# A change to a kernel

A Trainium2 kernel in Tile. Each change is traced through the code before it is run; then its result is given, and at the end why.

## The inputs

From the reference program:

~~~python
D_MODEL = 2048
BATCH = 1
SEQ = 256
DEPTH = 1
HEAD_DIM = 64
N_HEADS_TOTAL = D_MODEL // HEAD_DIM
MIX_WIDTH = N_HEADS_TOTAL * HEAD_DIM
N_NSA_HEADS = N_HEADS_TOTAL // 2
N_FOX_HEADS = N_HEADS_TOTAL - N_NSA_HEADS
NSA_GQA = 4
N_NSA_KV = N_NSA_HEADS // NSA_GQA
CMP_BLOCK = 32
CMP_STRIDE = 16
CMP_HIDDEN = 2 * HEAD_DIM
SLC_BLOCK = 64
SLC_TOP_N = 16
WINDOW = 512
Q_BLOCK = 128
SLC_Q_BLOCK = 64
REL_BUCKETS = 32
REL_MAX_DIST = 128
N_GROUPS = 4
EXPERTS_PER_GROUP = 8
N_EXPERTS = N_GROUPS * EXPERTS_PER_GROUP
EXPERT_TOP_K = 2
EXPERT_FF = D_MODEL // 4
NORM_EPS = 1e-6
NEG_INF = -1e30
FORCE_BONUS = 1e4
NSA_Q_COLS = N_NSA_HEADS * HEAD_DIM
NSA_KV_COLS = N_NSA_KV * HEAD_DIM
NSA_GATE_COLS = N_NSA_HEADS * 3
FOX_COLS = N_FOX_HEADS * HEAD_DIM
IN_SPLIT_SIZES = (NSA_Q_COLS,) + (NSA_KV_COLS,) * 6 + (NSA_GATE_COLS, FOX_COLS, FOX_COLS, FOX_COLS, N_FOX_HEADS)
IN_COLS = sum(IN_SPLIT_SIZES)
kernel_name = 'hybrid_nsa_fox_hmoe'
~~~

The reference program's inputs, by name, type and shape:

~~~text
x: float32 [1, 256, 2048]
attn_norm_w: float32 [1, 2048]
w_in: float32 [1, 2048, 5696]
cmp_pe_k: float32 [1, 32, 64]
cmp_pe_v: float32 [1, 32, 64]
cmp_k_w1: float32 [1, 2048, 128]
cmp_k_w2: float32 [1, 128, 64]
cmp_v_w1: float32 [1, 2048, 128]
cmp_v_w2: float32 [1, 128, 64]
rel_bias_table: float32 [32, 16]
fox_forget_b: float32 [1, 16]
nsa_out_norm_w: float32 [1, 1024]
fox_out_norm_w: float32 [1, 1024]
w_out: float32 [1, 2048, 2048]
ffn_norm_w: float32 [1, 2048]
router_group_w: float32 [1, 2048, 4]
router_group_b: float32 [1, 4]
router_expert_w: float32 [1, 2048, 32]
router_expert_b: float32 [1, 32]
expert_w_gate: float32 [1, 32, 2048, 512]
expert_w_up: float32 [1, 32, 2048, 512]
expert_w_down: float32 [1, 32, 512, 2048]
final_norm_w: float32 [2048]
~~~

## The kernel

This version passes the check below. Parts that the changes do not touch are left out, as marked.

~~~python
import math
from collections import deque
from contextlib import ExitStack
import numpy as np
import concourse.bass as bass
import concourse.tile as tile
from concourse import mybir
from concourse._compat import with_exitstack
F32 = mybir.dt.float32
F32R = mybir.dt.float32r
I32 = mybir.dt.int32
BF16 = mybir.dt.bfloat16
AF = mybir.ActivationFunctionType
ALU = mybir.AluOpType
AX = mybir.AxisListType
PSUM = bass.MemoryType.PSUM
DRAM = bass.MemoryType.DRAM
P = 128
T = 256
D = 2048
EPS = 1e-6
NEG = -1e30
NBLK = 15
OHW = 544
CAP = 64
NM4 = 8
SLOTS = ["s0"] + [f"a{i}" for i in range(11)] + ["x0", "x2", "r0", "r1", "r2", "x1", "x3", "c0", "c1", "c2"]
NS = len(SLOTS)
TEMP = (15, 19, 20, 21)
PERM = [i for i in range(NS) if i not in TEMP]
DMA_AHEAD = 3
LAST = ((0, 512), (512, 512), (1024, 256), (1280, 256), (1536, 256), (1792, 128), (1920, 128))
C_Q, C_KC, C_KS, C_KW, C_G, C_FQ, C_FK, C_FV, C_FF = (
    0, 1024, 1536, 2048, 2560, 2608, 3632, 4656, 5680)
K_ID, K_IO, K_KEEP = 0, 128, 192
# ... lines 36 to 61 left out
def tile_kernel(ctx: ExitStack, tc: tile.TileContext, a: dict, out):
    nc = tc.nc
    pe, act, dve, pool, sp = nc.tensor, nc.scalar, nc.vector, nc.gpsimd, nc.sync
    w_in, w_out = a["w_in"], a["w_out"]
    cp = ctx.enter_context(tc.tile_pool(name="cp", bufs=1))
    drp = ctx.enter_context(tc.tile_pool(name="drp", bufs=1, space=DRAM))
# ... lines 68 to 70 left out
    psb = ps_st.enter_context(tc.tile_pool(name="psb", bufs=4, space=PSUM))
    psa = ps_st.enter_context(tc.tile_pool(name="psa", bufs=3, space=PSUM))
    def bank(name, tag="b"):
        if tag == "o":
            return psa.tile([P, 512], F32, tag="o", name=name, bufs=1)
        return (psb if tag == "b" else psa).tile([P, 512], F32, tag=tag, name=name)
    big = ctx.enter_context(tc.tile_pool(name="big", bufs=1, reuse_waits="tile"))
    fs_st, rt_st = ExitStack(), ExitStack()
    fs = fs_st.enter_context(tc.tile_pool(name="fs", bufs=1))
    wr = fs.tile([P, 16, 36], F32, name="wr")
    rb = fs.tile([P, 36], F32, name="rb")
    with tc.using_default_side("right"):
        fp = rt_st.enter_context(tc.tile_pool(name="fp", bufs=1))
        wk = rt_st.enter_context(tc.tile_pool(name="wk", bufs=2))
        ap_q = rt_st.enter_context(tc.tile_pool(name="ap_q", bufs=2))
    def m4(name, shape=(P, 4, T), dt=F32):
        return ap_q.tile(list(shape), dt, tag="m4", name=name, bufs=NM4)
    def mm(o, l, r, start, stop):
        pe.matmul(o, l, r, start=start, stop=stop, skip_group_check=True)
    xs = cp.tile([P, 2, D], F32, name="xs")
    cst = cp.tile([P, K_KEEP], F32, name="cst")
    csf = fs.tile([P, K_W - K_KEEP], F32, name="csf")
    sp.dma_start(cst, a["cst"][:, 0:K_KEEP])
    def x_load(c0, c1):
        for t in range(2):
            sp.dma_start(xs[:, t, c0:c1], a["x"][t * P:(t + 1) * P, c0:c1])
    vec_in = fp.tile([P, P], F32, name="vec_in")
    for r0, nm, n in ((0, "attn_norm_w", 16), (16, "nsa_out_norm_w", 8), (24, "fox_out_norm_w", 8),
                      (32, "cmp_pe_k", 16), (48, "cmp_pe_v", 16)):
        act.dma_start(vec_in[r0:r0 + n, :], a[nm].rearrange("(k p) -> k p", p=P))
    def const(c0, n):
        return csf[:, c0 - K_KEEP:c0 - K_KEEP + n]
    ident = cst[:, K_ID:K_ID + P]
    ones = const(K_U + P - 1, 1)
    lt = fs.tile([P, P], BF16, name="lt")
    onesb = fs.tile([P, P], BF16, name="onesb")
    pool.memset(onesb, 1.0)
    neg_half = cp.tile([P, 1], F32, name="neg_half")
    pool.memset(neg_half, -0.5)
    onesq = fs.tile([P, P], F32, name="onesq")
    pool.memset(onesq, 1.0)
    def rstd_of(dst, ssq, n, name):
        k = ssq.shape[1]
        v = cp.tile([P, k], F32, tag=f"rstd{k}", name=name, bufs=2)
        dve.tensor_scalar(v, ssq, 1.0 / n, EPS, ALU.mult, ALU.add)
        pool.tensor_tensor(dst, v, neg_half.broadcast_to([P, k]), ALU.pow)
    items = []
    raws, halves = {}, {}
    def stream_dma(i, part=None):
        if i >= len(items):
            return
        nm, src, _, _, jump = items[i]
        if not part:
            raws[i] = big.tile([P, 4, 512], F32, tag=f"r{i % 3}", name=f"raw_{nm}")
        dst, src = raws[i], src.rearrange("(k p) n -> p k n", p=P)
        if jump:
            for q in range(2):
                sp.dma_start(dst[:, :, 256 * q:256 * q + 256], src[:, :, jump * q:jump * q + 256])
        elif part is not None:
            sp.dma_start(dst[:, 2 * part:2 * part + 2, :], src[:, 2 * part:2 * part + 2, :])
        else:
            sp.dma_start(dst, src)
    def stream_conv(h):
        i, hf = divmod(h, 2)
        if i >= len(items):
            return
        nm = items[i][0]
        cv = big.tile([P, 2, 2, 512], F32R, tag=f"c{h % 3}", name=f"cv_{nm}_{hf}")
        hi, lo = cv[:, 0], cv[:, 1]
        r = raws[i][:, 2 * hf:2 * hf + 2, :]
        act.activation(hi, r, AF.Copy)
        dve.tensor_tensor(lo, r, hi.bitcast(F32), ALU.subtract)
        halves[h] = (hi, lo)
    misc = deque()
    units = deque()
    ob = {}
    def attn_pipe():
        prev = None
        while True:
            ob["idle"] = prev is None and not units
            u = units.popleft() if units else None
            if u is not None:
                u.a()
# ... lines 154 to 163 left out
    def background():
        while misc:
            try:
                next(misc[0])
                break
            except StopIteration:
                misc.popleft()
        next(pipe)
    def run_items(lo_i, hi_i, after=None):
        for i in range(lo_i, hi_i):
            _, _, chunk, post, _ = items[i]
            stream_dma(i + DMA_AHEAD)
            for kk in range(4):
                h = 2 * i + kk // 2
                if kk % 2 == 0:
                    stream_conv(h + 2)
                hi, lo = halves[h]
                chunk(kk, hi[:, kk % 2, :], lo[:, kk % 2, :])
                background()
            if post is not None:
                post()
            if after is not None:
                after(i)
    xhl = [big.tile([P, 8, T], F32R, tag=f"x{i}", name=f"xhl{i}") for i in range(4)]
    def xh(k):
        return xhl[k // 8][:, k % 8, :]
    def xl(k):
        return xhl[2 + k // 8][:, k % 8, :]
    oraw = fp.tile([P, 16, T], F32, name="oraw")
    ssx = cp.tile([P, 2, 2], F32, name="ssx")
    rsx = cp.tile([P, 2], F32, name="rsx")
    sx = cp.tile([P, 2], F32, name="sx")
    rsb = fp.tile([P, T], F32, name="rsb")
    def square(t, n):
        ns = slice(n * 1024, (n + 1) * 1024)
        act.activation(oraw[:, 0:4, :].rearrange("p a b -> p (a b)"), xs[:, t, ns], AF.Square,
                       accum_out=ssx[:, t, n:n + 1])
    def x_rstd():
        dve.tensor_tensor(sx, ssx[:, :, 0], ssx[:, :, 1], ALU.add)
        rstd_of(rsx, sx, D, "vx")
    def x_rows():
        for t in range(2):
            dve.tensor_scalar(oraw[:, 4, t * P:(t + 1) * P], ident, rsx[:, t:t + 1], None, ALU.mult)
        yield
        yield
        brs = bank("brs", "s")
        mm(brs[:, :T], onesq, oraw[:, 4, :], True, True)
        act.copy(rsb, brs[:, :T])
    vec = cp.tile([P, 64], F32, name="vec")
    pv = bank("pv", "s")
    pe.transpose(pv[:, :64], vec_in[0:64, :], ident[:64, :64])
    act.copy(vec, pv[:, :64])
    w_attn, w_nsa, w_fox, pek, pev = vec[:, 0:16], vec[:, 16:24], vec[:, 24:32], vec[:, 32:48], vec[:, 48:64]
    def x_chunk(k):
        b = bank(f"xt{k}", "s")
        for t in range(2):
            pe.transpose(b[:, t * P:(t + 1) * P], xs[:, t, k * P:(k + 1) * P], ident)
        act.activation(xh(k), b[:, :T], AF.Copy, scale=w_attn[:, k:k + 1])
        dve.scalar_tensor_tensor(xl(k), b[:, :T], w_attn[:, k:k + 1], xh(k).bitcast(F32),
                                 ALU.mult, ALU.subtract)
    def t_mm(ps, col0, k, hi, lo, first):
        st = first and k == 0
        cs = slice(col0, col0 + P)
        mm(ps, hi[:, cs], xh(k), st, False)
        mm(ps, hi[:, cs], xl(k), False, False)
        mm(ps, lo[:, cs], xh(k), False, k == 15)
    def n_mm(ps, t, col0, n, k, hi, lo, first):
        st = first and k == 0
        tk = slice(t * P, (t + 1) * P)
        cs = slice(col0, col0 + n)
        mm(ps, xh(k)[:, tk], hi[:, cs], st, False)
        mm(ps, xh(k)[:, tk], lo[:, cs], False, False)
        mm(ps, xl(k)[:, tk], hi[:, cs], False, k == 15)
    def project(col, kind, name, post, jump=0):
        b = []
        def chunk(kg, kk, hi, lo):
            k = kg * 4 + kk
            if not b:
                b.extend(bank(f"{name}_ps{i}") for i in range(2))
            if kind == "T":
                for ct in range(4):
                    t_mm(b[ct // 2][:, (ct % 2) * T:(ct % 2) * T + T], ct * P, k, hi, lo, ct % 2 == 0)
            else:
                for ct in range(2):
                    t_mm(b[0][:, ct * T:ct * T + T], ct * P, k, hi, lo, ct == 0)
                for t in range(2):
                    n_mm(b[1][:, t * 256:t * 256 + 256], t, 256, 256, k, hi, lo, t == 0)
        for kg in range(4):
            items.append((f"{name}{kg}", w_in[kg * 512:(kg + 1) * 512, col:col + jump + (256 if jump else 512)],
                          lambda kk, hi, lo, kg=kg: chunk(kg, kk, hi, lo),
                          (lambda: post(b)) if kg == 3 else None, jump))
    kc2 = []
    def row_scale(dst, src, f=None, s0=0):
        n, c, w = src.shape
        r = rsb[0:n, s0:s0 + w].unsqueeze(1).broadcast_to([n, c, w])
        if f is None:
            dve.tensor_tensor(dst, src, r, ALU.mult)
        else:
            dve.scalar_tensor_tensor(dst, src, f, r, ALU.mult, ALU.mult)
    def post_kcv(b):
        kc2.extend(m4(f"kc2_{i}") for i in range(2))
        misc.append(evac_kcv(b))
        misc.append(gates())
        misc.append(compress())
# ... lines 268 to 280 left out
    gate = fp.tile([P, 2, 48], F32, name="gate")
    nc_dr = drp.tile([16, T], F32, name="nc_dr")
    rv_dr = drp.tile([16, 384], F32, name="rv_dr")
    fbb = fp.tile([P, 16], F32, name="fbb")
    oh = fp.tile([P, OHW], F32, name="oh")
    tab = fp.tile([P, 64], F32, name="tab")
    pool.memset(tab, 0.0)
    cb = fp.tile([P, 2, 8, 2, 16], F32, name="cb")
    w2 = fp.tile([P, 2, 2, 64], F32, name="w2")
    w64 = m4("w64", (P, 16, 64))
    def early_loads():
        sp.dma_start(w64[:, :, 0:48], w_in[:, C_G:C_G + 48].rearrange("(k p) n -> p k n", p=P))
        sp.dma_start(w64[:, :, 48:64], w_in[:, C_FF:C_FF + 16].rearrange("(k p) n -> p k n", p=P))
        sp.dma_start(oh, a["oh"])
        for j in range(4):
            sp.dma_start(tab[32 * j:32 * j + 32, 16 * j:16 * j + 16], a["rel_bias_table"])
        sp.dma_start(fbb, a["fox_forget_b"].rearrange("(o h) -> o h", o=1).broadcast_to([P, 16]))
        for i, nm in enumerate("kv"):
            for r in range(2):
                sp.dma_start(w2[:, i, r, :], a[f"cmp_{nm}_w2"])
    def w1_loads():
        for i, nm in enumerate("kv"):
            w1 = oraw[:, 8 * i:8 * i + 8, :].rearrange("p a b -> p (a b)").rearrange("p (l h) -> p l h", l=16)
            sp.dma_start(w1, a[f"cmp_{nm}_w1"].rearrange("(l q) h -> q l h", q=P))
            w1s.append(w1)
# ... lines 306 to 308 left out
    def gates():
        w1_loads()
        bgt = bank("bgt", "o")
        for k in range(16):
            mm(bgt[:64, :T], w64h[:, k, :], xh(k), k == 0, False)
# ... lines 314 to 327 left out
        z = fp.tile([P, 2, 16], F32, name="z")
        nz = fp.tile([P, 2, 16], F32, name="nz")
# ... lines 330 to 371 left out
    kcd = fp.tile([P, 4, 2, 16], F32, name="kcd")
    pool.memset(kcd, 0.0)
    vcbd = []
    def compress():
# ... lines 376 to 391 left out
        sg = wk.tile([P, P], F32, tag="pr", name="sg", bufs=4)
# ... lines 393 to 401 left out
        hk = wk.tile([P, 64], F32, tag="pr", name="hk", bufs=4)
        dve.tensor_copy(hk, bt[:, 0:64])
        hv = wk.tile([P, 4, 4, 16], F32, tag="pr", name="hv", bufs=4)
# ... lines 405 to 424 left out
    def post_kv(b, br):
        kt = m4(f"kT{br}")
        for gp in range(2):
            src = b[0][64 * gp:64 * gp + 64, :].rearrange("p (c t) -> p c t", c=2)
            row_scale(kt[0:64, gp::2, :], src)
            act.copy(kt[64:128, gp::2, :], kt[0:64, gp::2, :])
        vt = fp.tile([P, 2, T], F32, name=f"vN{br}")
        for t in range(2):
            act.activation(vt[:, t, :], b[1][:, t * 256:t * 256 + 256], AF.Copy, scale=rsx[:, t:t + 1])
        kT[br], vN[br] = kt, vt
    sq = fp.tile([P, 2, T], F32, name="sq")
    class Unit:
        def __init__(self, name, q, k, bias, v, gmul, first, last, pair):
            self.__dict__.update(locals())
        def a(self):
            name = self.name
            bias = self.bias()
            st = wk.tile([P, 2, 2], F32, tag="st", name=f"st_{name}", bufs=3)
            sm = wk.tile([P, 2, 2], F32, tag="sm", name=f"sm_{name}", bufs=3)
# ... lines 444 to 451 left out
            for h in range(2):
                pr = wk.tile([P, 384], F32, tag="pr", name=f"pr_{name}_{h}", bufs=4)
# ... lines 454 to 459 left out
            for h in range(2):
                dve.tensor_scalar(sm[:, h], sm[:, h], 1e-30, None, ALU.max)
                dve.reciprocal(sm[:, h], sm[:, h])
                if self.gmul is not None:
# ... lines 464 to 466 left out
        def b(self):
            self.t = []
            for h in range(2):
                pr = self.p[h]
                tp = bank(f"t_{self.name}_{h}", "s")
                pe.transpose(tp[:, P:2 * P], pr[:, 0:P], ident)
                pe.transpose(tp[:, 2 * P:3 * P], pr[:, P:2 * P], ident)
                pe.transpose(tp[:, 0:P], pr[:, 2 * P:3 * P], ident)
                pT = wk.tile([P, 384], F32, tag="pT", name=f"pT_{self.name}_{h}", bufs=4)
                (act.copy if h else dve.tensor_copy)(pT, tp[:, 0:384])
                self.t.append(pT)
        def c(self):
            pr = self.pair
            if self.first:
                pr["o"] = bank(f"o{pr['i']}", "o")
            oT = pr["o"]
            hp = [slice(0, 64), slice(64, 128)]
            nsa = pr["i"] < 8
            for h in range(2):
                mm(oT[hp[h], 0:T], self.v[h][0], self.t[h][:, 0:T], self.first, False)
            for h in range(2):
                mm(oT[hp[h], P:T], self.v[h][1], self.t[h][:, T:T + P], False, self.last and not nsa)
            if self.last:
                i = pr["i"]
                if nsa:
                    G, j = divmod(i, 4)
                    mm(oT[:, :T], vcbd[0][:, G, j, :], pTc[G], False, True)
                act.copy(oraw[:, i, :], oT[:, :T])
                part = i // 8
                if i % 8 == 0:
                    pool.tensor_tensor(sq[:, part, :], oraw[:, i, :], oraw[:, i, :], ALU.mult)
                else:
                    s2 = wk.tile([P, T], F32, tag="s2", name=f"s2_{i}", bufs=1)
                    pool.tensor_tensor(s2, oraw[:, i, :], oraw[:, i, :], ALU.mult)
                    pool.tensor_tensor(sq[:, part, :], sq[:, part, :], s2, ALU.add)
    def evac_q(b, name):
        q = m4(name)
        for i in range(2):
            row_scale(q[:, 2 * i:2 * i + 2, :], b[i].rearrange("p (c t) -> p c t", c=2), 0.125)
        return q
# ... lines 507 to 509 left out
    def compressed(G, q):
        csc = bank(f"csc{G}", "s")
        for t in range(2):
            for r in range(4):
                o0 = (t * 4 + r) * 32
                mm(csc[:, o0:o0 + 32], q[:, r, t * P:(t + 1) * P],
                   kcd[:, 2 * G + r // 2].rearrange("p h c -> p (h c)"), t == 0 and r == 0, True)
        yield
        scs = wk.tile([P, 16, 16], F32, tag="scs", name=f"scs{G}", bufs=1)
        mx = wk.tile([P, 16], F32, tag="mx", name=f"mx{G}", bufs=1)
        ss = wk.tile([P, 16], F32, tag="ss", name=f"ss{G}", bufs=1)
        pcm = wk.tile([P, 2, P], F32, tag="pcm", name=f"pcm{G}", bufs=1)
        pool.memset(pcm, 0.0)
        scv = scs[:, :, 0:NBLK]
        for t in range(2):
            dve.tensor_tensor(scv[:, 8 * t:8 * t + 8],
                              csc[:, P * t:P * t + P].rearrange("p (u c) -> p u c", c=16)[:, :, 0:NBLK],
                              cb[:, t, 4 * G:4 * G + 4].rearrange("p r h c -> p (r h) c")[:, :, 0:NBLK], ALU.add)
        dve.tensor_reduce(mx, scv, AX.X, ALU.max)
        dve.tensor_scalar(mx, mx, -1e29, None, ALU.max)
        dve.tensor_tensor(scv, scv, mx.unsqueeze(2).broadcast_to([P, 16, NBLK]), ALU.subtract)
        yield
        act.activation(scv, scv, AF.Exp)
        yield
        dve.tensor_reduce(ss, scv, AX.X, ALU.add)
        dve.tensor_scalar(ss, ss, 1e-30, None, ALU.max)
        dve.reciprocal(ss, ss)
        dve.tensor_tensor(ss.rearrange("p (t h) -> p t h", t=2), ss.rearrange("p (t h) -> p t h", t=2),
# ... lines 538 to 540 left out
        for _ in range(4):
            yield
        bpt = bank(f"bpt{G}", "s")
        for t in range(2):
            pe.transpose(bpt[:, t * P:(t + 1) * P], pcm[:, t], ident)
        pt = fp.tile([P, T], F32, name=f"pTc{G}")
        act.copy(pt, bpt[:, :T])
        pTc[G] = pt
        yield
    def nsa_bias(g):
        if g not in biases:
            bias = ap_q.tile([P, 4, T], F32, tag="m6", name=f"bias{g}", bufs=2)
            act.dma_start(bias, bass.AP(tensor=rv_dr.tensor, offset=rv_dr.offset + 4 * g * 384,
                                        ap=[[1, P], [384, 4], [1, T]]))
            biases[g] = bias
        return biases[g]
    def post_q(b, G):
        q = evac_q(b, f"q{G}")
        misc.append(compressed(G, q))
        for j in range(4):
# ... lines 561 to 564 left out
            def bias_of(g=g, hs=hs, nxt=j % 2 == 1):
                bi = nsa_bias(g)
                if nxt:
                    nsa_bias(g + 1) if g < 3 else fox_bias(0)
                return [(bi[:, hh, P - 1::-1], bi[:, hh, T - 1::-1]) for hh in hs]
            for br in range(2):
# ... lines 571 to 573 left out
    def fox_bias(p):
        if ("f", p) not in biases:
            fb = ap_q.tile([P, 4, 3, P], F32, tag="m6", name=f"fb{p}", bufs=2)
            act.dma_start(fb[:, :, 0:2, :].rearrange("p h a b -> p h (a b)"),
                          bass.AP(tensor=nc_dr.tensor, offset=nc_dr.offset + 2 * p * T,
                                  ap=[[0, P], [T, 4], [1, T]]))
            cm = const(K_CM, P).unsqueeze(1).broadcast_to([P, 4, P])
            pool.tensor_tensor(fb[:, :, 2, :], fb[:, :, 0, :], cm, ALU.add)
            pool.tensor_tensor(fb[:, :, 1, :], fb[:, :, 1, :], cm, ALU.add)
            biases["f", p] = fb
        return biases["f", p]
    fx = {}
    def post_fkv(b, G, hf):
# ... lines 587 to 591 left out
        for j in range(2):
# ... lines 593 to 595 left out
            def bias_of(p=p, hs=hs, nxt=j == 1):
                fb = fox_bias(p - p % 2)
                if nxt and p < 7:
                    fox_bias(p + 1)
                return [(fb[:, hh, 2, :], fb[:, hh, 0:2, :].rearrange("p a b -> p (a b)")) for hh in hs]
            units.append(Unit(f"f{p}", q[:, 2 * hf + j, :], [kv[64 * h:64 * h + 64, j, :] for h in range(2)], bias_of,
                              [[kv[:, 2 + t, 64 * (2 * j + h):64 * (2 * j + h) + 64] for t in range(2)]
                               for h in range(2)],
                              None, True, True, pair))
    project(C_KC, "T", "kcv", post_kcv)
    project(C_KS, "TN", "kvs", lambda b: post_kv(b, 0))
# ... lines 607 to 615 left out
    rso = cp.tile([P, 4], F32, name="rso")
    ssh = cp.tile([P, 2, 4], F32, name="ssh")
    fw = cp.tile([P, 16], F32, name="fw")
    def router_loads():
        sp.dma_start(fw.rearrange("p (j i) -> p j i", j=4), a["ffn_norm_w"].rearrange("(j p i) -> p j i", p=P, i=4))
        for nm, c0, n in (("group", 0, 4), ("expert", 4, 32)):
            st = m4(f"wr_{nm}", (P, 4, 4, n))
            sp.dma_start(st.rearrange("p j i n -> p j (i n)"),
                         a[f"router_{nm}_w"].rearrange("(j p i) n -> p j (i n)", p=P, i=4))
            pool.tensor_copy(wr[:, :, c0:c0 + n], st.rearrange("p j i n -> p (j i) n"))
            sp.dma_start(rb[:, c0:c0 + n], a[f"router_{nm}_b"].rearrange("(o h) -> o h", o=1).broadcast_to([P, n]))
    def split_o(i):
        wv = (w_nsa, w_fox)[i // 8][:, i % 8:i % 8 + 1]
        act.activation(ob["hi"][i // 8][:, i % 8, :], oraw[:, i, :], AF.Copy, scale=wv)
        dve.scalar_tensor_tensor(ob["lo"][i // 8][:, i % 8, :], oraw[:, i, :], wv, ob["hi"][i // 8][:, i % 8, :].bitcast(F32),
                                 ALU.mult, ALU.subtract)
    def o_split(part):
        for i, nm in enumerate(("hi", "lo")):
            ob.setdefault(nm, []).append(big.tile([P, 8, T], F32R, tag=f"x{2 * i + part}", name=f"o{nm}{part}"))
    def split_later(i):
        split_o(i)
        yield
    def rs_o(part):
        bs = bank(f"bs{part}", "s")
        for t in range(2):
            mm(bs[:, t:t + 1], sq[:, part, t * P:(t + 1) * P], ones, t == 0, True)
        sso = cp.tile([P, 2], F32, name=f"sso{part}")
        dve.tensor_copy(sso, bs[:, 0:2])
        rstd_of(rso[:, 2 * part:2 * part + 2], sso, 1024, f"vo{part}")
    def out_block(part, n):
        b = []
        ns = slice(n * 512, (n + 1) * 512)
        def chunk(kg, kk, hi, lo):
            if not b:
                b.extend(bank(f"wo{part}{n}{t}") for t in range(2))
            k = part * 8 + kg * 4 + kk
            st, en = kg + kk == 0, kg == 1 and kk == 3
            oh_, ol_ = ob["hi"][part], ob["lo"][part]
            ki = k % 8
            for t in range(2):
                tk = slice(t * P, (t + 1) * P)
                mm(b[t], oh_[:, ki, tk], hi, st, False)
                mm(b[t], oh_[:, ki, tk], lo, False, False)
                mm(b[t], ol_[:, ki, tk], hi, False, en)
        def post():
            for t in range(2):
                dve.scalar_tensor_tensor(xs[:, t, ns], b[t], rso[:, 2 * part + t:2 * part + t + 1], xs[:, t, ns],
                                         ALU.mult, ALU.add)
            if part == 1:
                misc.append(logits(n))
        for kg in range(2):
            r0 = part * 1024 + kg * 512
            items.append((f"wo{part}{n}{kg}", w_out[r0:r0 + 512, ns],
                          lambda kk, hi, lo, kg=kg: chunk(kg, kk, hi, lo), post if kg == 1 else None, 0))
    for part in range(2):
        for n in range(4):
            out_block(part, n)
    def logits(n):
        ns = slice(n * 512, (n + 1) * 512)
        if n == 0:
            ob["lg"] = bank("blg", "o")
        blg = ob["lg"]
        hT = fs.tile([P, 4, T], F32, tag="hT", name=f"hT{n}")
        if n < 3:
            yield
        for t in range(2):
            jk = hT[:, 2 * t:2 * t + 2, :].rearrange("p i s -> p (i s)")
            act.activation(jk, xs[:, t, ns], AF.Square, accum_out=ssh[:, t, n:n + 1])
        fwb = fw[:, 4 * n:4 * n + 4]
        for t in range(2):
            tk = slice(t * P, (t + 1) * P)
            b = bank(f"bt{n}{t}", "s").rearrange("p (i s) -> p i s", i=4)
            for i in range(4):
                pe.transpose(b[:, i, :], xs[:, t, n * 512 + i:(n + 1) * 512:4], ident)
            m = 2 if t and n == 3 else 4
            dve.tensor_tensor(hT[:, 0:m, tk], b[:, 0:m], fwb[:, 0:m].unsqueeze(2).broadcast_to([P, m, P]), ALU.mult)
            for i in range(m, 4):
                act.activation(hT[:, i, tk], b[:, i], AF.Copy, scale=fwb[:, i:i + 1])
            if n < 3:
                yield
        if n < 3:
            for _ in range(4):
                yield
        for t in range(2):
            for i in range(4):
                mm(blg[:, t * 64:t * 64 + 36], hT[:, i, t * P:(t + 1) * P], wr[:, 4 * n + i, :],
                   n + i + t == 0, n == 3 and i == 3)
        yield
    w_g, w_u, w_d = a["expert_w_gate"], a["expert_w_up"], a["expert_w_down"]
    loads = []
    for pr in range(16):
        for nm, w in (("g", w_g), ("u", w_u)):
            for j in range(4):
                for e in range(2):
                    loads.append(((nm, pr, j, e),
                                  w[2 * pr + e, j * 512:(j + 1) * 512, :].rearrange("(p i) f -> p (i f)", i=4)))
        if pr < 15:
            for i in range(4):
                for e in range(2):
                    loads.append((("d", pr, i, e), w_d[2 * pr + e].rearrange("(p i) f -> p i f", i=4)[:, i, :]))
        else:
            for c0, cw in LAST:
                for e in range(2):
                    loads.append((("d", pr, c0, e),
                                  w_d[2 * pr + e].rearrange("(p i) f -> p i f", i=4)[:, :, c0:c0 + cw]))
    loads.append((("fnw",), a["final_norm_w"].rearrange("(o h) -> o h", o=1).broadcast_to([P, D])))
    loads.insert(24 * 15 + 20, loads.pop())
    wt = {}
    ring = {"next": 0, "used": 0, "ready": 1}
    def slot(i, shape, name):
        tag = SLOTS[i]
        return (ob["ringa"] if tag[0] == "a" else big).tile(shape, F32, tag=tag, name=name)
    def ring_slot(k):
        return k if k < NS else PERM[(k - NS) % len(PERM)]
    def expert_load():
        k = ring["next"]
        n = len(PERM)
        free = k < ring["ready"] if k < NS else (PERM[k - NS] if k < NS + n else k - n) < ring["used"]
        if k >= len(loads) or not free:
            return False
        key, src = loads[k]
        t_ = slot(ring_slot(k), [P, D], "_".join(map(str, ("e",) + key)))
        if len(src.shape) == 3:
            t_ = t_[:, :src.shape[1] * src.shape[2]].rearrange("p (i n) -> p i n", i=src.shape[1])
        sp.dma_start(t_, src)
        wt[key] = t_
        ring["next"] = k + 1
        return True
    def used(n=1):
        ring["used"] += n
        while expert_load():
            pass
# ... lines 748 to 756 left out
    for i in range(4):
        _, _, chunk, post, _ = items[i]
        stream_dma(i + DMA_AHEAD)
        for kk in range(4):
            k = 4 * i + kk
            if k == 0:
                x_chunk(0)
                x_chunk(1)
                stream_conv(0)
                x_chunk(2)
                stream_conv(1)
            if k + 3 < 16:
                x_chunk(k + 3)
            if k in (5, 8, 11, 13):
                n = (5, 8, 11, 13).index(k)
                square(n % 2, n // 2)
            if k == 14:
                x_rstd()
            h = 2 * i + kk // 2
            if kk % 2 == 0:
                stream_conv(h + 2)
            hi, lo = halves[h]
            chunk(kk, hi[:, kk % 2, :], lo[:, kk % 2, :])
        if post is not None:
            post()
    pool.tensor_copy(lt, const(K_L, P))
    def at(i):
        if i == 11:
            nsa_bias(0)
        if i == 24:
            router_loads()
        if i == 28:
            expert_load()
        if i == n_proj - 3:
            o_split(0)
            for q in range(8):
                misc.append(split_later(q))
            rs_o(0)
    run_items(4, n_proj, at)
    o_split(1)
    for i in range(8, 12):
        misc.append(split_later(i))
    def at2(i):
        k = i - n_proj
        if ob["idle"] and "done" not in ob:
            ob["done"] = True
            for q in range(12, 16):
                split_o(q)
            rs_o(1)
            rt_st.close()
            with tc.using_default_side("right"):
                ob["ringa"] = ctx.enter_context(tc.tile_pool(name="ringa", bufs=1, reuse_waits="tile"))
        if "done" in ob:
            ring["ready"] = 12 if k < 7 else 14 + max(0, k - 11) if k < 15 else NS
            for _ in range(1 if k < 12 else NS):
                expert_load()
    run_items(n_proj, len(items), at2)
    while misc:
        background()
    rsh = cp.tile([P, 2], F32, name="rsh")
    ssr = cp.tile([P, 2], F32, name="ssr")
    dve.tensor_reduce(ssr, ssh, AX.X, ALU.add)
    rstd_of(rsh, ssr, D, "vh")
    blg = ob["lg"]
    io64 = cst[:, K_IO:K_IO + CAP]
    def slot_scale(s1, rk):
        for t in range(2):
            for e in range(2):
                dve.tensor_scalar(s1[:, t, CAP * e:CAP * e + CAP], io64, rk[:, t, e:e + 1], rsh[:, t:t + 1],
                                  ALU.is_equal, ALU.mult)
    NG = 8
    room = fs.tile([P, 4 * T], F32, tag="hT", name="room")
    left = [0]
    def small(*shape):
        n = math.prod(shape)
        t_ = room[:, left[0]:left[0] + n]
        left[0] += n
        return t_ if len(shape) == 1 else t_.rearrange("p (a b) -> p a b", b=shape[1])
    lge, lgg = small(2, 32), small(2, 4)
    for lg, c0, c1 in ((lge, 4, 36), (lgg, 0, 4)):
        for t in range(2):
            dve.scalar_tensor_tensor(lg[:, t, :], blg[:, t * 64 + c0:t * 64 + c1], rsh[:, t:t + 1], rb[:, c0:c1],
                                     ALU.mult, ALU.add)
    def first_max(src):
        m, n = src.shape[1:]
        mx, eq, mi = small(m), small(m, n), small(m)
        yield mx, eq
        dve.tensor_reduce(mx, src, AX.X, ALU.max)
        yield
        dve.tensor_tensor(eq, src, mx.unsqueeze(2).broadcast_to([P, m, n]), ALU.is_equal)
        yield
        dve.scalar_tensor_tensor(eq, eq, -1000.0, const(K_I8, n).unsqueeze(1).broadcast_to([P, m, n]),
                                 ALU.mult, ALU.add)
        yield
        dve.tensor_reduce(mi, eq, AX.X, ALU.min)
        yield
        dve.tensor_tensor(eq, eq, mi.unsqueeze(2).broadcast_to([P, m, n]), ALU.is_equal)
        yield
    def pairs(x):
        return x.rearrange("p t (g e) -> p (t g) e", e=8)
    el = pairs(lge)
    s_g, s_1 = first_max(lgg), first_max(el)
    (mg, ohg), (m1, oh1) = next(s_g), next(s_1)
    for _ in range(5):
        next(s_1)
        next(s_g)
    em2 = small(NG, 8)
    dve.scalar_tensor_tensor(em2, oh1, 3.0 * NEG, el, ALU.mult, ALU.add)
    eg = small(2, 4)
    dve.tensor_tensor(eg, lgg, mg.unsqueeze(2).broadcast_to([P, 2, 4]), ALU.subtract)
    act.activation(eg, eg, AF.Exp)
    s_2 = first_max(em2)
    m2, oh2 = next(s_2)
    e2, wa, wb = small(NG), small(NG), small(NG)
    pg = small(2)
    next(s_2)
    dve.tensor_tensor(e2, m2, m1, ALU.subtract)
# ... lines 874 to 882 left out
    sel = fs.tile([P, 2, 32], BF16, name="sel")
    s12 = small(NG, 8)
    ohg8 = ohg.rearrange("p t g -> p (t g)").unsqueeze(2).broadcast_to([P, NG, 8])
    dve.tensor_tensor(s12, oh1, oh2, ALU.add)
    dve.tensor_tensor(pairs(sel), s12, ohg8, ALU.mult)
    brk = bank("brk", "s")
    mm(brk[:, 0:32], lt, sel[:, 0, :], True, True)
    mm(brk[:, 32:64], onesb, sel[:, 0, :], False, False)
    mm(brk[:, 32:64], lt, sel[:, 1, :], False, True)
    comb = cp.tile([P, 2, 32], F32, name="comb")
    rkm = cp.tile([P, 2, 32], F32, name="rkm")
    pgs = small(2, 4)
    dve.tensor_tensor(pgs, ohg, pg.unsqueeze(2).broadcast_to([P, 2, 4]), ALU.mult)
    dve.tensor_tensor(wa, wa, pgs.rearrange("p t g -> p (t g)"), ALU.mult)
    dve.scalar_tensor_tensor(rkm, brk[:, 0:64].rearrange("p (t e) -> p t e", t=2), 1.0, sel, ALU.add, ALU.mult)
    s1_0 = cp.tile([P, 2, P], F32, name="s1_0")
    slot_scale(s1_0, rkm[:, :, 0:2])
    dve.tensor_tensor(wb, wa, e2, ALU.mult)
    dve.tensor_tensor(oh1, oh1, wa.unsqueeze(2).broadcast_to([P, NG, 8]), ALU.mult)
    dve.tensor_tensor(oh2, oh2, wb.unsqueeze(2).broadcast_to([P, NG, 8]), ALU.mult)
    dve.tensor_tensor(pairs(comb), oh1, oh2, ALU.add)
    rm1 = cp.tile([P, 1], F32, name="rm1")
    rm2 = cp.tile([1, 1], F32, name="rm2")
    rmx = cp.tile([1, 1], I32, name="rmx")
    def largest_slot():
        brm = psm.tile([P, 512], F32, tag="A", name="brm")
        dve.tensor_reduce(rm1, rkm, AX.XY, ALU.max)
        pe.transpose(brm[0:1, 0:P], rm1, ident)
        dve.tensor_reduce(rm2, brm[0:1, 0:P], AX.X, ALU.max)
        dve.tensor_copy(rmx, rm2)
    ps_st.close()
    fs_st.close()
    mp = ctx.enter_context(tc.tile_pool(name="mp", bufs=2, reuse_waits="tile"))
    psm = ctx.enter_context(tc.tile_pool(name="psm", bufs=2, space=PSUM, reuse_waits="tile"))
    used(0)
    def slot_weight(nm_, rk, cbn):
        sc = mp.tile([P, 2, P], F32, tag="sc", name=f"sc_{nm_}", bufs=1)
        for t in range(2):
            for e in range(2):
                dve.tensor_scalar(sc[:, t, CAP * e:CAP * e + CAP], io64, rk[:, t, e:e + 1], cbn[:, t, e:e + 1],
                                  ALU.is_equal, ALU.mult)
        return sc
    def one_hots(nm_, rk, cbn):
        s1 = mp.tile([P, 2, P], F32, tag="s1", name=f"s1_{nm_}", bufs=1)
        slot_scale(s1, rk)
        return s1, slot_weight(nm_, rk, cbn)
    def gather_j(nm_, xg, s1, j):
        xt_ = mp.tile([P, 4, P], F32, tag="xg", name=f"xg{nm_}{j}", bufs=4)
        xg.append(xt_)
        bx = psm.tile([P, 512], F32, tag="A", name=f"bx{nm_}{j}")
        for t in range(2):
            for i in range(4):
                mm(bx[:, i * P:(i + 1) * P], xs[:, t, j * 512 + i:(j + 1) * 512:4], s1[:, t, :],
                   i == 0 and t == 0, t == 1)
        dve.tensor_tensor(xt_, bx.rearrange("p (i s) -> p i s", i=4),
                          fw[:, 4 * j:4 * j + 4].unsqueeze(2).broadcast_to([P, 4, P]), ALU.mult)
    def flip(nm_, sc):
        bt = psm.tile([P, 512], F32, tag="A", name=f"bsc{nm_}")
        for t in range(2):
            pe.transpose(bt[:, t * P:(t + 1) * P], sc[:, t, :], ident)
        scT = mp.tile([P, T], F32, tag="scT", name=f"scT{nm_}")
        act.copy(scT, bt[:, :T])
        return scT
    def half_in(nm_, nm, xg, w, done=None, b=None, js=range(4)):
        if b is None:
            b = psm.tile([P, 512], F32, tag="GU", name=f"b{nm}{nm_}")
        for j in js:
            for i in range(4):
                for e in range(2):
                    hs = slice(CAP * e, CAP * e + CAP)
                    mm(b[hs, :], xg[j][:, i, hs], w(j, e)[:, i * 512:(i + 1) * 512], j + i == 0, j == 3 and i == 3)
            if done is not None:
                done()
        return b
    hids, ys, y = [], [], []
    def hidden(nm_, bg_, bu_):
        if not hids:
            hids.append(slot(TEMP[0], [P, 4, 512], "hids"))
        hids.append(hids[0][:, len(hids) % 2])
        hg = hids[-1]
        act.activation(hg, bg_, AF.Silu)
        dve.tensor_tensor(hg, hg, bu_, ALU.mult)
        return hg
    def hidden_t(nm_, hg):
        bh = psm.tile([P, 512], F32, tag="A", name=f"bh{nm_}")
        for i in range(4):
            pe.transpose(bh[:, i * P:(i + 1) * P], hg[:, i:512:4], ident)
        hT = hids[0][:, 2 + len(hids) % 2].rearrange("p (i s) -> p i s", i=4)
        act.copy(hT, bh.rearrange("p (i s) -> p i s", i=4))
        return hT
    def down(nm_, hT, w, done=None):
        by = [psm.tile([P, 512], F32, tag="Y", name=f"by{nm_}{n}", bufs=4) for n in range(4)]
        for i in range(4):
            for n in range(4):
                for e in range(2):
                    hs = slice(CAP * e, CAP * e + CAP)
                    mm(by[n][hs, :], hT[:, i, hs], w(i, e)[:, n * 512:(n + 1) * 512], i == 0, i == 3)
            if done is not None:
                done()
# ... lines 982 to 984 left out
        for n in range(4):
            (act.copy if n % 2 else dve.tensor_copy)(ys[0][:, n], by[n])
    def scatter(nm_, scT, yt, ns, base):
        cw = ns.stop - ns.start
        for t in range(2):
            bo = psm.tile([P, 512], F32, tag="A", name=f"bo{nm_}{ns.start}{t}")
            mm(bo[:, :cw], scT[:, t * P:(t + 1) * P], yt[:, :cw], True, True)
            dve.tensor_tensor(y[t][:, ns], base[t][:, ns], bo[:, :cw], ALU.add)
    def down_cols(nm_, hT, w, c):
        c0, cw = c
        by = psm.tile([P, 512], F32, tag="Y", name=f"by{nm_}{c0}", bufs=4)
        for i in range(4):
            for e in range(2):
                hs = slice(CAP * e, CAP * e + CAP)
                mm(by[hs, :cw], hT[:, i, hs], w(c0, e)[:, i, :], i == 0, i == 3)
        k = c0 % 512
        act.copy(ys[0][:, c0 // 512, k:k + cw], by[:, :cw])
    def scatter_cols(nm_, scT, c):
        c0, cw = c
        k = c0 % 512
        scatter(nm_, scT, ys[0][:, c0 // 512, k:k + cw], slice(c0, c0 + cw), y)
    xst = [xs[:, t, :] for t in range(2)]
    def pair_cols(x, pr):
        return x[:, :, 2 * pr:2 * pr + 2]
    s1, sc = s1_0, slot_weight("0", pair_cols(rkm, 0), pair_cols(comb, 0))
    xg = []
    bgs = psm.tile([P, 512], F32, tag="GU", name="bg0")
# ... lines 1012 to 1019 left out
    for pr in range(16):
        nm_ = str(pr)
        gu = [bgs] if pr == 0 else []
        for h in "gu"[len(gu):]:
            gu.append(half_in(nm_, h, xg, lambda j, e: wt[h, pr, j, e], lambda: used(2)))
# ... lines 1025 to 1031 left out
        if pr < 15:
            for j in range(2):
                gather_j(str(pr + 1), xg, s1, j)
        hT = hidden_t(nm_, hg)
        if pr < 15:
            for j in range(2, 4):
                gather_j(str(pr + 1), xg, s1, j)
            down(nm_, hT, lambda i, e: wt["d", pr, i, e], lambda: used(2))
            scT2 = flip(str(pr + 1), sc)
            def late(nm_=nm_, scT=scT, base=xst if pr == 0 else y):
                for n in range(4):
                    scatter(nm_, scT, ys[0][:, n], slice(n * 512, (n + 1) * 512), base)
            scT = scT2
    def final(nm_, cols, fnw, o, begin, end):
        n = len(cols)
        ssy = mp.tile([P, 2, n], F32, tag="ssy", name=f"ssy{nm_}")
        sy = mp.tile([P, 2], F32, tag="sy", name=f"sy{nm_}")
        rsy = mp.tile([P, 2], F32, tag="rsy", name=f"rsy{nm_}")
        ahead = iter(cols)
        for ci, c in enumerate(cols):
            for _ in range(2 if ci == 2 else 1):
                if ci < n - 1:
                    begin(next(ahead))
# ... lines 1055 to 1057 left out
            end(c)
            ns = slice(c[0], c[0] + c[1])
            last = ci == n - 1
            for t in range(2):
                jk = hids[0][:, t, :c[1]]
                if last and t:
                    dve.scalar_tensor_tensor(jk, y[t][:, ns], 1.0, y[t][:, ns], ALU.mult, ALU.mult,
                                             accum_out=ssy[:, t, ci:ci + 1])
                else:
                    act.activation(jk, y[t][:, ns], AF.Square, accum_out=ssy[:, t, ci:ci + 1])
            if last:
                for k in (ci - 1, ci):
                    dve.scalar_tensor_tensor(sy, ssy[:, :, k], 1.0 / D, sy, ALU.mult, ALU.add)
                pool.tensor_tensor(rsy, sy, neg_half.broadcast_to([P, 2]), ALU.pow)
            for t in range(2):
                (dve if last else pool).tensor_tensor(o[t][:, ns], y[t][:, ns], fnw[:, ns], ALU.mult)
        for n in range(4):
            ns = slice(n * 512, (n + 1) * 512)
            act.activation(o[0][:, ns], o[0][:, ns], AF.Copy, scale=rsy[:, 0:1])
            dve.tensor_scalar(o[1][:, ns], o[1][:, ns], rsy[:, 1:2], None, ALU.mult)
            for t in range(2):
                sp.dma_start(out[t * P:(t + 1) * P, ns], o[t][:, ns])
    o = [slot(ring_slot(len(loads) + t), [P, D], f"o{t}") for t in range(2)]
    final("a", LAST, wt["fnw",], o, lambda c: down_cols("15", hT, lambda c0, e: wt["d", 15, c0, e], c),
          lambda c: scatter_cols("15", scT, c))
    man.__exit__(None, None, None)
    over = nc.values_load(rmx, min_val=0, max_val=T)
    with tc.If(over >= CAP + 1):
        for r in range(1, T // CAP):
            with tc.For_i(0, 32, 2) as e0:
                nm_ = f"r{r}"
                rk = mp.tile([P, 2, 2], F32, tag="rk", name=f"rk{r}")
                cbn = mp.tile([P, 2, 2], F32, tag="cbn", name=f"cbn{r}")
# ... lines 1091 to 1098 left out
                def dyn(w, j, e, down_=False):
                    t_ = slot(next(turn), [P, D], f"dyn{nm_}{j}{e}")
                    if down_:
                        src = w[bass.ds(e0 + e, 1)].rearrange("o (p i) f -> p i (o f)", i=4)[:, j, :]
                    else:
                        src = w[bass.ds(e0 + e, 1), j * 512:(j + 1) * 512, :].rearrange("o (p i) f -> p (o i f)", i=4)
                    sp.dma_start(t_, src)
                    return t_
                gu = []
                for w in (w_g, w_u):
                    ws = {(j, e): dyn(w, j, e) for j in range(4) for e in range(2)}
                    gu.append(half_in(nm_, "gu"[len(gu)], xg, lambda j, e: ws[j, e]))
                hT = hidden_t(nm_, hidden(nm_, *gu))
                ws = {(i, e): dyn(w_d, i, e, True) for i in range(4) for e in range(2)}
                down(nm_, hT, lambda i, e: ws[i, e])
                for n in range(4):
                    scatter(nm_, scT, ys[0][:, n], slice(n * 512, (n + 1) * 512), y)
        fnw = slot(PERM[0], [P, D], "fnw_b")
        sp.dma_start(fnw, a["final_norm_w"].rearrange("(o h) -> o h", o=1).broadcast_to([P, D]))
        o = [slot(PERM[1 + t], [P, D], f"ob{t}") for t in range(2)]
        final("b", [(n * 512, 512) for n in range(4)], fnw, o,
              lambda c: None, lambda c: None)
_NAMES = ["x", "attn_norm_w", "w_in", "cmp_pe_k", "cmp_pe_v", "cmp_k_w1", "cmp_k_w2", "cmp_v_w1", "cmp_v_w2",
# ... lines 1122 to 1124 left out
def kernel(**inputs):
# ... lines 1126 to 1140 left out
    for name, v in host.items():
        arrays[f"in_{name}_dram"] = v
        aps[name] = nc.dram_tensor(f"in_{name}_dram", v.shape, mybir.dt.from_np(v.dtype), kind="ExternalInput").ap()
    out = nc.dram_tensor("out_0_dram", (T, D), F32, kind="ExternalOutput").ap()
# ... lines 1145 to 1149 left out
~~~

## The check

Each version is built for the chip and then run in the instruction-level simulator with its race detector on. The run must end, and the outputs must be finite and agree with the reference within bounds. A version can fail by a data race, a semaphore race, a deadlock, NaN or inf, wrong values, a read of memory that it has not written, or a refusal by the build. The simulator fills memory that was never written with NaN and refuses most reads of bytes that still belong to an earlier tile. Tile gives a tile its slot at its first write; tiles of one tag take their slots in the order in which the code first writes them, while other ready work may be reordered; a deadlock over slots is found when the kernel is built.

## Change 1, to the kernel above

~~~diff
--- before.py
+++ after.py
@@ -696,10 +696,10 @@
         if n < 3:
             for _ in range(4):
                 yield
-        for t in range(2):
+        for ts in ((slice(0, P), slice(P, T)) if n == 3 else (slice(0, T),)):
             for i in range(4):
-                mm(blg[:, t * 64:t * 64 + 36], hT[:, i, t * P:(t + 1) * P], wr[:, 4 * n + i, :],
-                   n + i + t == 0, n == 3 and i == 3)
+                mm(blg[64 * (i % 2):64 * (i % 2) + 36, ts], wr[:, 4 * n + i, :], hT[:, i, ts],
+                   n == 0 and i < 2, n == 3 and i >= 2)
         yield
     w_g, w_u, w_d = a["expert_w_gate"], a["expert_w_up"], a["expert_w_down"]
     loads = []
@@ -817,7 +817,6 @@
     ssr = cp.tile([P, 2], F32, name="ssr")
     dve.tensor_reduce(ssr, ssh, AX.X, ALU.add)
     rstd_of(rsh, ssr, D, "vh")
-    blg = ob["lg"]
     io64 = cst[:, K_IO:K_IO + CAP]
     def slot_scale(s1, rk):
         for t in range(2):
@@ -833,6 +832,14 @@
         left[0] += n
         return t_ if len(shape) == 1 else t_.rearrange("p (a b) -> p a b", b=shape[1])
     lge, lgg = small(2, 32), small(2, 4)
+    lgT = small(T)
+    act.copy(lgT[0:36, :], ob["lg"][0:36, :T])
+    dve.tensor_copy(lgT[64:100, :], ob["lg"][64:100, :T])
+    blg = bank("blt", "s")
+    for t in range(2):
+        for r0 in (0, 64):
+            mm(blg[:, t * 64:t * 64 + 36], lgT[r0:r0 + 36, t * P:(t + 1) * P], ident[r0:r0 + 36, r0:r0 + 36],
+               t + r0 == 0, r0 == 64)
     for lg, c0, c1 in ((lge, 4, 36), (lgg, 0, 4)):
         for t in range(2):
             dve.scalar_tensor_tensor(lg[:, t, :], blg[:, t * 64 + c0:t * 64 + c1], rsh[:, t:t + 1], rb[:, c0:c1],
~~~

### Trace

1. The diff, hunk by hunk.
Hunk 1, `logits(n)`: the router matmuls swap operands. `wr[:, 4n+i, :]` (128×36) becomes stationary and `hT[:, i, ts]` moving. The output goes to `blg` (tag "o", pool psa, bufs=1), partitions 0:36 for even i and 64:100 for odd i, columns `ts`. The start and stop flags change.
Hunk 2: `blg = ob["lg"]` is removed.
Hunk 3: a new `lgT = small(T)` is carved from `room` (tag "hT", pool fs). A ScalarE copy and a VectorE copy read `ob["lg"]`. A new bank "blt" (tag "s") receives four matmuls against `ident` slices at rows 0 and 64.

2. Hunk 1, shapes and legality. lhsT is [K=128, M=36], rhs is [128, 256] for n<3 and [128, 128] for n=3. The output has 36 partitions starting at 0 or 64 and at most 256 fp32 columns, within one bank. Start partitions 0 and 64 are legal column positions. Both operands are fp32 in SBUF.

3. Hunk 1, flags. Does one start clear another group's bits?
- n=0, i=0: start, partitions 0:36, clears quadrants 0 and 1, writes columns 0:256.
- n=0, i=1: start, partitions 64:100, clears quadrants 2 and 3. These are disjoint from the first pair, so i=0's bits survive.
- n=0, i=2 and i=3: no start, each adds on bits set over 0:256.
- n=1 and n=2: all four add.
- n=3: ts=0:128 then 128:256, i=0..3 add; stop at i≥2 for each half.

Each partition group sums 8 of the 16 chunks; together they hold the full logits transposed. `hT[:, i, tk]` is written for both t before the matmuls, and Tile tracks those reads. All matmuls use K=128, one row tile, with different column tiles on disjoint partitions. This closes.

4. Hunk 2. The only later use of `blg` is the `lge`/`lgg` loop, and hunk 3 rebinds the name before it. No instruction or wait is removed.

5. `room` and slot lifetime. `room` is [P, 1024] fp32, tag "hT", bufs=1. Its first write is now `act.copy(lgT[0:36, :], ...)`, which needs hT3 released. hT3's last readers are the n=3 matmuls, which the copy depends on anyway through `ob["lg"]`. No cycle forms.

6. Does `small` overflow `room`? Running count of words:
- lge 64, lgg 8: 72. lgT 256: 328, occupying 72:328.
- `first_max(lgg)`: 2+8+2 = 12, total 340. `first_max(el)`, m=8, n=8: 8+64+8 = 80, total 420.
- em2 64: 484. eg 8: 492. `first_max(em2)` 80: 572.
- e2, wa, wb 24: 596. pg 2: 598. s12 64: 662. pgs 8: 670.

Lines 874 to 882 are left out; 354 words remain for them. No overflow shows in the printed lines.

7. The two copies. They read `ob["lg"][0:36, :T]` and `[64:100, :T]`, exactly the written elements. Partitions match between source and destination, and both engines may read PSUM. They touch quadrants 0-1 and 2-3, and Tile serialises two engines on one bank of a tensor in any case. The later matmuls read `lgT[0:36]` and `lgT[64:100]` only, so partitions 36:64 and 100:128, still holding hT3's bytes, are never read.

8. PSUM space. Tag "s" already exists in psa with 3 slots, plus one "o" slot and 4 "b" slots: 8 banks, unchanged. "blt" is released after the two-by-two `scalar_tensor_tensor` reads, and "brk" follows with free slots.

9. The "blt" matmuls, values. lhsT `lgT[r0:r0+36, t*128:(t+1)*128]` is [36, 128]; rhs `ident[r0:r0+36, r0:r0+36]` is a 36×36 identity at the same start partition. The output is [128, 36].
- t=0, r0=0: start, clears the bank on all four quadrants, writes columns 0:36.
- t=0, r0=64: adds onto 0:36.
- t=1, r0=0: no start, bits on 64:100 are clear, so it overwrites.
- t=1, r0=64: adds onto 64:100.

Run in sequence, the result is tokens × 36 logits in the old layout, and the reads `blg[:, t*64+c0 : t*64+c1]` cover 0:36 and 64:100. The arithmetic is right.

10. The "blt" matmuls, ordering. Are they run in sequence? K=36, with operands starting at partition 0 for r0=0 and at partition 64 for r0=64. The Trainium skill, "TensorE: Matmul & The Clock Gate", states that the row tile position follows the operands' start partition, and that matmuls in distinct row groups run concurrently, starting a few nanoseconds apart. Rows 0:36 and rows 64:100 fall in different row groups. Both write partitions 0:128 of the same bank "blt", here even the same columns. The Trainium skill, "PSUM — Partial Sum Buffer", states that different row tiles cannot access one bank at the same time, that software must synchronise them, and that such writes into one bank and quadrant raise the collision error at 4 or more fp32 columns. These write 36.

11. Does any line separate them? Tile gives two TensorE instructions queue order only, which does not suffice across row tiles of one bank. The first pair: (t=0, r0=0) waits on the ScalarE copy, (t=0, r0=64) on the VectorE copy. Neither wait is on the completion of the other matmul. The second pair has all inputs ready: (t=1, r0=0) and (t=1, r0=64) follow back to back with no wait, as does (t=0, r0=64) into (t=1, r0=0). `skip_group_check=True` in `mm` concerns group checking and adds no order. No printed line closes this, and each row tile has no PSUM tile of its own.

12. Comparison with existing row-tiled work. In `Unit.c` the matmuls with h=0,1 write partitions 0:64 and 64:128, column tiles with K=128 operands. The score matmuls on `kv[64*h:64*h+64]` lie in left-out lines and are not used here.

13. Remaining places. The downstream routing reads `lge` and `lgg` as before. Summation order changes by fp32 rounding only. `ps_st.close()` comes after all uses of "blt".

14. Weighing. Flags, shapes, space and written bytes all close. The one open fault is three adjacent transitions between row tiles 0 and 64 writing the same bank and quadrants of "blt" with nothing beyond queue order. This is unordered on every schedule. The forecast is a PSUM bank conflict reported as a data race; a refusal at build of the same pattern is the second possibility.

Verdict before the run: it fails with a data race (chance of passing: 17 in 100).

### Result

The version failed with a data race.

~~~text
PsumBankConflict: PSUM bank conflict (core 0): PE WRITE(blt_4926) and the earlier PE WRITE(blt_4926) both use PSUM bank 4, partitions 0-31, and nothing orders them: the earlier instruction is PE instruction #3049 and engine PE is only synchronized with PE instructions through #3048. PSUM collision: two Tensor Engine matmuls from different row tiles (stationary operands at SBUF partitions 0 and 64, tiling mode 64x128) write the same PSUM bank quadrant (partitions 0-127 and 0-127) without ordering. The PE array runs different row tiles of one tiling mode concurrently; on trn2 this is NRT error 1004 (PSUM_COLLISION) at 4 or more fp32 columns per matmul and silently wrong sums at 1-2 columns.
Prior Instruction I-4927 :  PE Matmult wait:S[Activation_49]>=332 out=[dt.float32@blt_4926_set:[[512, 128], [1, 36]]] in=[dt.float32@cst_86_set:[[192, 36], [1, 36]], dt.float32@room_4923_set+72:[[1024, 36], [1, 128]]] start_tensor_calc=True stop_tensor_calc=False tile_size=(64, 128) tile_position=(0, 0) 
Current Instruction I-4928 :  PE Matmult wait:S[DVE_49]>=601 out=[dt.float32@blt_4926_set:[[512, 128], [1, 36]]] in=[dt.float32@cst_86_set+12352:[[192, 36], [1, 36]], dt.float32@room_4923_set+65608:[[1024, 36], [1, 128]]] start_tensor_calc=False stop_tensor_calc=True tile_size=(64, 128) tile_position=(64, 0) 
~~~

## Trying a fix

Steps 10 and 11 found this: I-4927, the r0=0 matmul, and I-4928, the r0=64 one, write PSUM bank 4 (blt_4926) from tile positions (0, 0) and (64, 0). Each row tile needs its own bank, with the halves summed on VectorE.

~~~diff
--- before.py
+++ after.py
@@ -836,12 +836,15 @@
     act.copy(lgT[0:36, :], ob["lg"][0:36, :T])
     dve.tensor_copy(lgT[64:100, :], ob["lg"][64:100, :T])
-    blg = bank("blt", "s")
+    blg = [bank(f"blt{r}", "s") for r in range(2)]
     for t in range(2):
-        for r0 in (0, 64):
-            mm(blg[:, t * 64:t * 64 + 36], lgT[r0:r0 + 36, t * P:(t + 1) * P], ident[r0:r0 + 36, r0:r0 + 36],
-               t + r0 == 0, r0 == 64)
+        for r in range(2):
+            r0 = 64 * r
+            mm(blg[r][:, t * 64:t * 64 + 36], lgT[r0:r0 + 36, t * P:(t + 1) * P], ident[r0:r0 + 36, r0:r0 + 36],
+               t == 0, True)
     for lg, c0, c1 in ((lge, 4, 36), (lgg, 0, 4)):
         for t in range(2):
-            dve.scalar_tensor_tensor(lg[:, t, :], blg[:, t * 64 + c0:t * 64 + c1], rsh[:, t:t + 1], rb[:, c0:c1],
+            dve.scalar_tensor_tensor(lg[:, t, :], blg[0][:, t * 64 + c0:t * 64 + c1], rsh[:, t:t + 1], rb[:, c0:c1],
+                                     ALU.mult, ALU.add)
+            dve.scalar_tensor_tensor(lg[:, t, :], blg[1][:, t * 64 + c0:t * 64 + c1], rsh[:, t:t + 1], lg[:, t, :],
                                      ALU.mult, ALU.add)
     def first_max(src):
~~~

Each bank now receives only one row tile, so queue order suffices inside it. Two of the three "s" slots are used, and brk can take the third; no room words are added. Each VectorE instruction reads one PSUM tensor. Start at t=0 leaves columns 64:100 clear, so t=1 overwrites. The remaining risks are changed rounding at a routing tie and a later fault hidden by the first; both look small. Chance of passing: 87 in 100.

The patched version passed the check.

The run confirms that one bank per row tile removes the conflict and that outputs stay within bounds; the patched version was not run on a chip. The patch cures the fault and leaves both row tiles free to overlap. A bank for each row tile is one cure and not, as the try put it, a need: a wait on the earlier matmul's completion before each change of row tile would meet the rule as well (not run). It gives up adding the halves in PSUM: a second "s" bank and four more VectorE instructions do it, after scaling by `rsh`. No other printed place needs mending.

## Why change 1 failed

The deciding rule comes from the message and from the Trainium skill, "PSUM — Partial Sum Buffer": different row tiles may not write one bank and quadrant at once, and software must order them. The four "blt" matmuls write 36 columns each, so a chip would be harmed too wherever they overlap (not run). Before the change, the router matmuls used all 128 rows and wrote tokens by logits directly, so no matmul sliced at partitions 0 and 64 was needed to turn them back.

The trace in hindsight. Steps 10 and 11 decided it, and both hold. The result settles the doubt of step 14: the build accepted the pattern and the race detector reported it. Step 6 rests partly on left-out lines; its total of 670 and remainder of 354 words recount, and the offset `+72` in the message confirms where `lgT` starts. Step 8's 3 slots for tag "s" rest on the default `bufs=3` of psa. Step 9's sums inside one bank were not tested: the patched version adds the halves on VectorE instead.

To carry over. When a change slices matmul operands at different start partitions (here 0 and 64 with 36 rows), check whether those matmuls write the same PSUM bank and quadrant.
